# A change to a kernel

A Trainium2 kernel in raw Bass for eight cores. Each change is traced through the code before it is run; then its result is given, and at the end why.

## The inputs

From the reference program:

~~~python
D_MODEL = 1024
BATCH = 1
SEQ = 128
DEPTH = 1
DEC_BATCH = 1
DEC_SEQ = 1024
PAST_LEN = 128
GRID_W = 64
N_ATT_HEADS = 8
ATT_HEAD_DIM = 64
ATT_WIDTH = N_ATT_HEADS * ATT_HEAD_DIM
WIN_ROWS = 8
WIN_COLS = 16
N_ML_HEADS = 4
ML_HEAD_DIM = 128
ML_WIDTH = N_ML_HEADS * ML_HEAD_DIM
MIX_WIDTH = ATT_WIDTH + ML_WIDTH
N_GATES = 4 * N_ML_HEADS
PROJ_WIDTH = 3 * ATT_WIDTH + 4 * ML_WIDTH + N_GATES
ML_CHUNK = 64
D_FF = 2816
CONV_WIDTH = 3
ROPE_THETA = 10000.0
Q_BLOCK = 128
EPS = 1e-6
kernel_name = 'hybrid_natten_mlstm_prefix_dit_step'
_drawn_inputs = setup_inputs
def setup_inputs(seed: int = 0) -> dict:
    key = jax.random.key(seed)
    ks = jax.random.split(key, 26)
    f32 = jnp.float32
    def nrm(k, shape, s=1.0):
        return jax.random.normal(k, shape, f32) * s
    L = DEPTH
    i_bias = nrm(ks[0], (L, 2, 1, N_ML_HEADS), 0.1)
    f_bias = jnp.linspace(3.0, 6.0, N_ML_HEADS, dtype=f32) + nrm(ks[1], (L, 2, 1, N_ML_HEADS), 0.1)
    b_gate = jnp.concatenate([i_bias, f_bias], axis=2).reshape(L, N_GATES)
    return {
        'x_prompt': nrm(ks[2], (BATCH, SEQ, D_MODEL)),
        'x_sample': nrm(ks[3], (DEC_BATCH, DEC_SEQ, D_MODEL)),
        'cache_k': nrm(ks[4], (DEC_BATCH, L, PAST_LEN, N_ATT_HEADS, ATT_HEAD_DIM)),
        'cache_v': nrm(ks[5], (DEC_BATCH, L, PAST_LEN, N_ATT_HEADS, ATT_HEAD_DIM)),
        'state_C': nrm(ks[6], (DEC_BATCH, L, 2, N_ML_HEADS, ML_HEAD_DIM, ML_HEAD_DIM), 0.1),
        'state_n': nrm(ks[7], (DEC_BATCH, L, 2, N_ML_HEADS, ML_HEAD_DIM), 0.1),
        'state_m': nrm(ks[8], (DEC_BATCH, L, 2, N_ML_HEADS), 0.5),
        'c': nrm(ks[9], (DEC_BATCH, D_MODEL)),
        'c_ctx': nrm(ks[10], (D_MODEL,)),
        'w_mod': nrm(ks[11], (L, D_MODEL, 6 * D_MODEL), 0.5 * D_MODEL ** -0.5),
        'b_mod': nrm(ks[12], (L, 6 * D_MODEL), 0.02),
        'norm1_g': 1.0 + nrm(ks[13], (L, D_MODEL), 0.02),
        'norm2_g': 1.0 + nrm(ks[14], (L, D_MODEL), 0.02),
        'w_in': nrm(ks[15], (L, D_MODEL, PROJ_WIDTH), D_MODEL ** -0.5),
        'b_gate': b_gate,
        'q_norm_g': 1.0 + nrm(ks[16], (L, ATT_HEAD_DIM), 0.02),
        'k_norm_g': 1.0 + nrm(ks[17], (L, ATT_HEAD_DIM), 0.02),
        'rpb': nrm(ks[18], (L, N_ATT_HEADS, 2 * WIN_ROWS - 1, 2 * WIN_COLS - 1), 0.1),
        'ml_norm_g': 1.0 + nrm(ks[19], (L, ML_WIDTH), 0.02),
        'w_out': nrm(ks[20], (L, MIX_WIDTH, D_MODEL), MIX_WIDTH ** -0.5),
        'w_up': nrm(ks[21], (L, D_MODEL, 2 * D_FF), D_MODEL ** -0.5),
        'conv_w': nrm(ks[22], (L, CONV_WIDTH, 2 * D_FF), CONV_WIDTH ** -0.5),
        'conv_b': nrm(ks[23], (L, 2 * D_FF), 0.02),
        'w_down': nrm(ks[24], (L, D_FF, D_MODEL), D_FF ** -0.5),
    }
def setup_inputs(seed=0):
    import zlib
    import numpy as np
    out = dict(_drawn_inputs(seed))
    spreads = {}
    factors = {'cache_k': 4.542,
     'cache_v': 3.4,
     'state_C': 8.0,
     'state_n': 8.0,
     'state_m': 8.0,
     'norm2_g': 8.0,
     'q_norm_g': 8.0,
     'k_norm_g': 8.203,
     'rpb': 49.611,
     'ml_norm_g': 25.117,
     'conv_b': 8.0}
    for name, (base, spread) in spreads.items():
        noise = np.random.default_rng([zlib.crc32(name.encode()), seed]).standard_normal(out[name].shape)
        drawn = base * np.exp(spread * noise) if base else spread * noise
        out[name] = __import__('jax').numpy.asarray(drawn.astype(out[name].dtype))
    for name, factor in factors.items():
        out[name] = (out[name] * factor).astype(out[name].dtype)
    return out
~~~

## The kernel

This version passes the check below. Parts that the changes do not touch are left out, as marked.

~~~python
from contextlib import ExitStack
import concourse.bass as bass
from concourse import mybir
F32 = mybir.dt.float32
F32R = mybir.dt.float32r
ALU = mybir.AluOpType
ACT = mybir.ActivationFunctionType
AX = mybir.AxisListType
CORES = 8
P = 128
D = 1024
KT = D // P
CTX = 128
LAT = 1024
GRID_W = 64
GRID_H = LAT // GRID_W
WIN_ROWS, WIN_COLS = 8, 16
AH, AD = 8, 64
# ... lines 19 to 27 left out
BLK = 512
LOG_AND_EXP = "natural_log_exp_and_others"
LATENT_CORES = CORES - 1
STEP = (LAT - 2) // LATENT_CORES
OWN = STEP + 2
NEAR = 5 * P
# ... lines 34 to 37 left out
CTX_AT = OWN - CTX
QT = OWN // 2
KEYS = NEAR + P
# ... lines 41 to 43 left out
DIRS = ((0, 0), (1, RB))
SC1, SH1, G1, SC2, SH2, G2 = range(6)
MOD_BLOCKS = 6 * D // BLK
# ... lines 47 to 54 stand in the diff
        out.extend(("m", b, k) for k in range(KT) for b in blocks)
    def weights(n):
        out.extend(("w", at[0] + i) for i in range(n))
        at[0] += n
    mod(0, 1)
    weights(GATE_N + IN_N // 2)
# ... lines 61 to 75 left out
STREAM = stream_order()
PLACE = {e: n for n, e in enumerate(STREAM)}
SPLITS = sum(1 for e in STREAM if e[0] == "w")
IN_AT = [GATE_N + IN_N * n for n in range(7)]
OUT_AT = GATE_N + 7 * IN_N
# ... lines 81 to 102 stand in the diff
    def __init__(self, eng, sem):
        self.eng, self.sem, self.k = eng, sem, 0
    def wait(self, ins):
        ins.then_inc(self.sem, 1)
        self.k += 1
        self.eng.wait_ge(self.sem, self.k)
class Weights:
# ... lines 110 to 141 stand in the diff
                else:
                    sp.wait_ge(self.mod_used, mod_turn(e[1]) * KT + e[2] + 1)
            sp.dma_start(self.raw_at(2 * q, 2), self.io["stream"][:, 2 * q:2 * q + 2, :]).then_inc(self.raw_in[PAIR_SLOT[q]], 16)
            self.loaded += 1
    def wait_raw(self, eng, e):
        q = PLACE[e] // 2
# ... lines 148 to 184 stand in the diff
    if not first:
        low()
    mm = pe.matmul(out, a[0], b, start=first, stop=last)
    return low() if first else mm
def three(pe, out, a, b, first, last):
    pe.matmul(out, a[0], b[0], start=first, stop=False)
# ... lines 191 to 194 left out
COLS = {}
for _name, _n in (("c", KT), ("b_mod", 6 * KT), ("gains", 2 * KT), ("b_gate", 1), ("qk_gain", 2), ("ml_gain", MH), ("m_init", 1),
                  ("flag", 1), ("edge", 1), ("conv_w", 3 * 2 * FT), ("conv_b", 2 * FT)):
    COLS[_name] = slice(sum(s.stop - s.start for s in COLS.values()), sum(s.stop - s.start for s in COLS.values()) + _n)
# ... lines 199 to 203 left out
def project(nc, io, keep, w, right):
    with ExitStack() as ctx, ExitStack() as far:
        def sb(name, shape, dt=F32):
            return ctx.enter_context(nc.sbuf_tensor(name, shape, dt))
        def ps(name, n):
            return ctx.enter_context(nc.psum_tensor(name, [P, n], F32))
# ... lines 210 to 215 stand in the diff
        keep["v_ml"] = v_ml = space[:, TT * MW:].rearrange("p (t h n) -> p t h n", t=TT, h=MH)
        h_far = far.enter_context(nc.sbuf_tensor("pj_h_far", [P, KT, 2, FAR], F32R, side="right"))
        far.close()
        keep["kT"] = kT = right.enter_context(nc.sbuf_tensor("keysT", [P, HP, KEYS], F32, side="right"))
        keep["v_at"] = v_at = right.enter_context(nc.sbuf_tensor("values", [P, AT, AW], F32, side="right"))
# ... lines 221 to 304 left out
        def _(sp):
            for j in range(4):
                sp.dma_start(xT[:, 2 * j:2 * j + 2, :], io["xT"][:, 2 * j:2 * j + 2, :]).then_inc(x_in[j], 16)
            w.load(sp, PLACE["m", 10, 0] + R)
        @block.gpsimd
        def _(pool):
            link = Links(pool, pool_link)
            def low_far(k):
                pool.wait_ge(far_shifted, k + 1)
                pool.tensor_tensor(h_far[:, k, 1, :], xT[:, k, NEAR:], h_far[:, k, 0, :].bitcast(F32), ALU.subtract).then_inc(h_lo_far, 1)
# ... lines 315 to 318 left out
            pool.wait_ge(w.released, IN_AT[MK] + KT)
            pool.dma_start(kT[:, :, NEAR:], io["cache_kT"]).then_inc(context_in, 16)
            pool.dma_start(v_at[:, NT, :], io["cache_v"]).then_inc(context_in, 16)
            for t in range(NT):
                pool.wait_ge(ak_summed, t + 1)
                link.wait(pool.tensor_scalar(ak_sum[:, t, :], ak_sum[:, t, :], 1.0 / AD, EPS, ALU.mult, ALU.add))
                pool.tensor_tensor(ak_sum[:, t, :], ak_sum[:, t, :], half[:, :], ALU.pow).then_inc(ak_rstd, 1)
            pool.wait_ge(context_in, 32)
        def wait_kv(eng, b, t):
            if t == TT - 1:
                eng.wait_ge(w.released, IN_AT[b] + KT)
            else:
                eng.wait_ge(kv_done, (TT - 1) * (b - MV) + t + 1)
# ... lines 332 to 346 left out
        def wait_tile(eng, b, t, done):
            if t == NT - 1:
                eng.wait_ge(w.released, IN_AT[b] + KT)
            else:
                eng.wait_ge(done, t + 1)
        @block.tensor
        def _(pe):
            def mod_slices(b, ks):
                for k in ks:
                    raw = w.wait_raw(pe, ("m", b, k))
                    pe.matmul(mod_row_bank(b), csilu[:, k:k + 1], raw, start=(k == 0), stop=(k == KT - 1)).then_inc(w.mod_taken, 1)
# ... lines 358 to 432 left out
            first, rest = range(KT // 2), range(KT // 2, KT)
# ... lines 434 to 617 left out
        def _(dve):
# ... lines 619 to 626 left out
            def mod_block(b, ks=range(KT)):
# ... lines 628 to 631 left out
                for k in ks:
                    raw = w.wait_raw(dve, ("m", b, k))
# ... lines 634 to 694 left out
            dve.wait_ge(w.released, GATE_N)
            bias = cols[:, COLS["b_gate"]]
            dve.scalar_tensor_tensor(out=li[:, :], in0=rows[0:RW, :], scalar=bias[0:RW], in1=li[:, :], op0=ALU.add, op1=ALU.add)
            link.wait(dve.tensor_scalar(run[:, :], rows[64:64 + RW, :], bias[64:64 + RW], None, ALU.add))
            dve.scalar_tensor_tensor(out=row_tmp, in0=run[:, :], scalar=-1.0, in1=run[:, :], op0=ALU.mult, op1=ALU.max).then_inc(soft_in, 1)
            dve.wait_ge(soft_out, 1)
            link.wait(dve.scalar_tensor_tensor(out=run[:, :], in0=run[:, :], scalar=0.0, in1=row_tmp, op0=ALU.min, op1=ALU.subtract))
            link.wait(dve.tensor_tensor(lf[:, :], run[:, :], lf[:, :], ALU.mult))
            link.wait(dve.tensor_tensor_scan(run[:, OWN:], lf[:, OWN:], lf[:, OWN:], 0.0, ALU.add, ALU.min))
            dve.tensor_tensor(tiny[:, 1:2], run[:, TOK - 1:TOK], cols[0:RW, COLS["m_init"]], ALU.add)
            link.wait(dve.tensor_tensor(li[:, OWN:], li[:, OWN:], lf[:, OWN:], ALU.subtract))
# ... lines 706 to 710 left out
            dve.tensor_scalar(tiny[:, 3:4], tiny[:, 2:3], -1.0, None, ALU.mult).then_inc(state_m, 1)
# ... lines 712 to 716 left out
            link.wait(dve.tensor_tensor(res[:, 0, :], own[:, 1, :], res[:, 2, :], ALU.subtract))
# ... lines 718 to 762 left out
            def add_own(b, to):
                for c, bank in enumerate(own_banks(b)):
                    dve.wait_ge(own_read, (MQ, MO, AQ).index(b) * 4 + c + 1)
# ... lines 766 to 772 left out
            link.wait(dve.tensor_scalar(q_gain[:, :], cols[:, COLS["qk_gain"]][:, 0:1], AD ** -0.5, None, ALU.mult))
# ... lines 774 to 776 left out
            def scale_ak(t):
# ... lines 778 to 781 left out
                dve.tensor_tensor(heads(ak_norm[t % 2]), heads(token_bank(t)), ak_sum[:, t, :].rearrange("p (h a) -> p h a", a=1).to_broadcast([P, AH, AD]),
                                  ALU.mult).then_inc(ak_scaled, 1)
# ... lines 784 to 790 left out
            link.wait(dve.tensor_tensor(q[:, :, :], q[:, :, :], angles("cos_q", MH), ALU.mult))
            dve.tensor_tensor(flat, flat, q_tmp, ALU.add)
            dve.wait_ge(own_sum, 12)
            dve.tensor_tensor(rms_sq, q_raw, q_raw, ALU.mult).then_inc(rms_in, 1)
# ... lines 795 to 811 left out
UNITS = AH * 2
def mix(nc, io, keep, w):
    with ExitStack() as ctx:
        def sb(name, shape, dt=F32):
            return ctx.enter_context(nc.sbuf_tensor(name, shape, dt))
        def sem(name):
            return ctx.enter_context(nc.semaphore(name))
# ... lines 819 to 824 stand in the diff
        state = sb("mx_state", [P, 2, MH, HD])
        n_rep = [sb(f"mx_n_rep{j}", [P, P]) for j in range(2)]
        k_own = sb("mx_k_own", [P, MH, 2, P])
# ... lines 828 to 835 left out
        bias = [sb(f"mx_bias{j}", [P, KEYS]) for j in range(3)]
# ... lines 837 to 840 left out
        low = sb("mx_low", [P, UNITS])
# ... lines 842 to 877 left out
        summed = sem("mx_summed")
        heads_taken = sem("mx_heads_taken")
        vec_link = sem("mx_vec_link")
# ... lines 881 to 887 stand in the diff
        def row(n):
            return DIRS[n % 2][1] + n // 2
        def bank(pair, n, width):
            return big[pair][:, n % 2 * BLK:n % 2 * BLK + width]
        def score_bank(n):
            return (singles if n == 1 else big[n % 2])[0:QT, 0:KEYS]
        @block.sync
        def _(sp):
            def load_bias(n):
                if n >= 3:
                    sp.wait_ge(biased, n - 2)
                sp.dma_start(bias[n % 3][0:QT, :], io["bias"][n]).then_inc(bias_in[n % 3], 16)
            sp.dma_start(causal[:, :, :, :], io["causal"]).then_inc(causal_in, 16)
            sp.dma_start(state[:, :, :, :], io["start"]).then_inc(start_in, 16)
            for n in range(3):
                load_bias(n)
            sp.dma_start(io["new_k"], kT[:, :, 0:OWN]).then_inc(outs, 16)
            sp.dma_start(io["new_v"], v_at[:, 0:2, :]).then_inc(outs, 16)
            sp.dma_start(io["new_m"], keep["m_out"][:, :]).then_inc(outs, 16)
            ahead = PLACE["m", MOD_BLOCKS - 2, 0] + R
            w.load(sp, ahead // 2 * 2)
            sp.wait_ge(state_done, N)
            sp.dma_start(io["new_state"], state[:, :, :, :]).then_inc(outs, 16)
            for n in range(UNITS):
                if n + 3 < UNITS:
                    load_bias(n + 3)
                w.load(sp, (ahead + sum(m < n for m in MOD_AT)) // 2 * 2)
            w.load(sp, (ahead + 2 * KT) // 2 * 2)
            sp.wait_ge(outs, 64)
        @block.gpsimd
        def _(pool):
            for n in range(N):
                if n >= 2:
                    pool.wait_ge(upd_done, n - 1)
# ... lines 922 to 928 stand in the diff
                if n >= 2:
                    pe.wait_ge(bc_read, n - 1)
# ... lines 931 to 963 left out
            def at_scores(n):
# ... lines 965 to 976 left out
                pe.matmul(out[:, BLK:KEYS], q, kT[:, h // 2, BLK:KEYS], start=True, stop=True).then_inc(scored, 1)
# ... lines 978 to 1029 left out
        def _(act):
            link = Links(act, act_link)
            def spread(n):
# ... lines 1033 to 1035 left out
                act.activation(bc[n % 3][:, :], bank(0, n, NR), ACT.Copy).then_inc(bc_read, 1)
# ... lines 1037 to 1039 left out
            def spread_n(n):
# ... lines 1041 to 1043 left out
                act.activation(n_rep[n % 2][:, :], ones[:, :], ACT.Identity, scale=state[:, n % 2, n // 2, MD:HD]).then_inc(n_done, 1)
            for t in range(2):
                act.wait_ge(turned, t + 1)
                act.activation(k_own[:, :, t, :], one[2 + t][:, :].rearrange("p (h n) -> p h n", h=MH), ACT.Copy).then_inc(turned_read, 1)
# ... lines 1048 to 1053 left out
            def exps(n):
                act.wait_ge(biased, n + 1)
                p = prob[n % 3][0:QT, :]
                act.activation(p, p, ACT.Exp, scale=-1.0, bias=low[0:QT, n:n + 1], accum_out=total[0:QT, n:n + 1]).then_inc(expd, 1)
            def take_probs(n):
# ... lines 1059 to 1061 left out
                act.activation(probT[n % 2], one[n % 2][:, 0:AT * QT].rearrange("p (t n) -> p t n", t=AT), ACT.Copy).then_inc(taken, 1)
# ... lines 1063 to 1067 left out
            for n in range(UNITS + 4):
# ... lines 1069 to 1077 left out
                if n == GATED - 2:
                    act.wait_ge(h_sum_read, 2)
                    link.wait(act.activation(den[:, 0, :, :], den[:, 0, :, :], ACT.Ln, scale=1.0 / MD, bias=keep["eps"][:, 0:1]))
                    act.activation(den[:, 0, :, :], den[:, 0, :, :], ACT.Exp, scale=-0.5).then_inc(h_rstd, 1)
                if n == GATED + 1:
                    act.wait_ge(h_out, 1)
                    act.activation(mixed[:, HP:, 0, :], num[:, 1, :, :], ACT.Copy).then_inc(ml_hi, 1)
        @block.vector
        def _(dve):
# ... lines 1087 to 1097 left out
            def queries(n):
                if n >= 2:
                    dve.wait_ge(nd_done, n - 1)
                dve.tensor_tensor(qw[n % 2][:, :], q_ml[:, n // 2, :], bc[n % 3][:, OWN:2 * OWN], ALU.mult).then_inc(qw_done, 1)
            def new_state(n):
# ... lines 1103 to 1106 left out
                dve.scalar_tensor_tensor(out=c, in0=c, scalar=bc[n % 3][:, 3 * OWN:3 * OWN + 1], in1=one[n % 2][:, 0:HD],
                                         op0=ALU.mult, op1=ALU.add).then_inc(state_done, 1)
# ... lines 1109 to 1113 left out
            def take(n):
# ... lines 1115 to 1118 left out
                link.wait(dve.scalar_tensor_tensor(out=d, in0=out[:, OWN:], scalar=-1.0, in1=bc[n % 3][:, 2 * OWN:3 * OWN], op0=ALU.mult, op1=ALU.max))
                link.wait(dve.tensor_tensor(d, d, out[:, OWN:], ALU.max))
                link.wait(dve.reciprocal(d, d))
                dve.tensor_tensor(num[:, r, h, :], out[:, 0:OWN], d, ALU.mult).then_inc(nd_read, 1)
# ... lines 1123 to 1125 left out
            def add_bias(n):
# ... lines 1127 to 1130 left out
                dve.tensor_tensor_reduce(prob[n % 3][0:QT, :], score_bank(n), bias[n % 3][0:QT, :], -1.0, 3e38, ALU.add, ALU.min,
                                         low[0:QT, n:n + 1]).then_inc(biased, 1)
# ... lines 1133 to 1135 left out
            def mod_slice(j):
                b, k = MOD_BLOCKS - 2 + j // KT, j % KT
                raw = w.wait_raw(dve, ("m", b, k))
# ... lines 1139 to 1143 left out
                else:
                    dve.wait_ge(w.mod_used, mod_turn(b) * KT + k)
                    op = dve.scalar_tensor_tensor(out=a, in0=raw, scalar=keep["csilu"][:, k:k + 1], in1=a, op0=ALU.mult, op1=ALU.add)
                op.then_inc(w.mod_used, 1)
# ... lines 1148 to 1158 left out
            for n in range(UNITS + 4):
# ... lines 1160 to 1163 left out
                if n == 4:
                    take_sums(1)
                if 2 <= n <= UNITS + 1:
# ... lines 1167 to 1174 stand in the diff
                if n == GATED:
                    dve.wait_ge(h_rstd, 1)
                    link.wait(dve.tensor_tensor(num[:, 0, :, :], num[:, 0, :, :], den[:, 0, :, :], ALU.mult))
                    for h in range(MH):
                        g = COLS["ml_gain"].start + h
                        op = dve.scalar_tensor_tensor(out=num[:, 1, h, :], in0=num[:, 0, h, :], scalar=cols[:, g:g + 1], in1=keep["o_gate"][:, h, :],
                                                      op0=ALU.mult, op1=ALU.mult)
                    op.then_inc(h_out, 1)
                if n == GATED + 2:
# ... lines 1184 to 1190 stand in the diff
            return ctx.enter_context(nc.semaphore(name))
        w.grow(nc, ctx)
        cols, modc, mixed = keep["cols"], keep["mod"], keep["mix"]
        xo = sb("fi_x", [P, KT, OWN])
        x1 = sb("fi_x1", [P, KT, OWN])
        sq = xn = y = sb("fi_y", [P, KT, OWN])
        rstd = sb("fi_rstd", [P, OWN])
        gain = sb("fi_gain", [P, KT])
        h2 = sb("fi_h2", [P, KT, 2, OWN], F32R)
# ... lines 1200 to 1205 stand in the diff
        heads_turned = sem("fi_heads_turned")
        heads_hi = sem("fi_heads_hi")
        heads_lo = sem("fi_heads_lo")
        x_in = sem("fi_x_in")
        x1_done = sem("fi_x1_done")
        squared = sem("fi_squared")
        g2_out = sem("fi_g2_out")
        g2_read = sem("fi_g2_read")
        summed = sem("fi_summed")
        rstd_done = sem("fi_rstd_done")
# ... lines 1216 to 1221 stand in the diff
        conv_done = sem("fi_conv_done")
        silu_done = sem("fi_silu_done")
        g_done = sem("fi_g_done")
# ... lines 1225 to 1228 left out
        x1_cols = sem("fi_x1_cols")
# ... lines 1230 to 1232 left out
        block = ctx.enter_context(nc.Block())
        U = UP_BLOCKS
        HALF = KT // 2
        def out_slices(b):
# ... lines 1237 to 1248 stand in the diff
            w.load(sp, len(STREAM))
            for first, end in ((0, 4), (4, 7), (7, KT)):
                sp.wait_ge(y_done, end)
                sp.dma_start(io["y"][:, first:end, :], y[:, first:end, :]).then_inc(y_out, 16)
            sp.wait_ge(y_out, 48)
        @block.gpsimd
        def _(pool):
# ... lines 1256 to 1269 stand in the diff
                at = slice(c * P, c * P + P)
                return pair(pe, out[:, c, 0:2 * OWN], w.parts(i, at), x, first, last)
            for half in range(2):
# ... lines 1273 to 1275 left out
            def by_columns(out, slices, xs, first, done):
                for c in range(4):
                    for n, i in enumerate(slices):
# ... lines 1279 to 1281 left out
                        if c == 3:
                            mm.then_inc(w.released, 1)
                    if c < 3:
                        mm.then_inc(done, 1)
            for n, i in enumerate(out_slices(0)):
# ... lines 1287 to 1291 left out
                mm.then_inc(w.released, 1)
# ... lines 1293 to 1297 left out
            for j in range(KT):
                mm = pe.matmul(banks[1][:, 0, j:j + 1], keep["mod_acc"][j // 4][:, j % 4 * P:(j % 4 + 1) * P], keep["ones"][:, 0:1], start=True, stop=True)
            mm.then_inc(g2_out, 1)
            for b in range(U):
                if b == 1:
                    pe.wait_ge(g2_read, 1)
                if b >= 2:
# ... lines 1305 to 1315 stand in the diff
                rest = FT - KT if d else FT
                for f in range(rest):
                    i = DOWN_AT + d * FT + f
# ... lines 1319 to 1323 left out
                    mm.then_inc(w.released, 1)
            by_columns(banks[(U + 1) % 2], range(SPLITS - KT, SPLITS), lambda n: g[:, rest + n, :, :], False, y_cols)
        @block.scalar
        def _(act):
            link = Links(act, act_link)
            def square(k):
                act.wait_ge(x1_done, k + 1)
                act.activation(sq[:, k, :], x1[:, k, :], ACT.Square).then_inc(squared, 1)
# ... lines 1332 to 1342 stand in the diff
            link.wait(act.activation(rstd[:, :], banks[0][:, 0, 0:OWN], ACT.Ln, scale=1.0 / D, bias=keep["eps"][:, 0:1]))
            act.activation(rstd[:, :], rstd[:, :], ACT.Exp, scale=-0.5).then_inc(rstd_done, 1)
            for k in range(KT):
# ... lines 1346 to 1352 stand in the diff
                    act.wait_ge(u_done, b - 1)
                act.activation(lows[b % 2][:, :, :], banks[b % 2][:, :, OWN:2 * OWN], ACT.Copy).then_inc(lows_read, 1)
            def centre(b):
# ... lines 1356 to 1358 left out
                for c in range(4):
# ... lines 1360 to 1362 left out
                    act.activation(conv[b % 2][:, c, :], u[b % 2][:, c, :], ACT.Identity, scale=cols[:, tap:tap + 1], bias=cols[:, off:off + 1])\
# ... lines 1364 to 1366 left out
                act.activation(conv[b % 2][:, 0:2, :], conv[b % 2][:, 0:2, :], ACT.Silu).then_inc(silu_done, 1)
            def high_g(b):
                act.wait_ge(g_done, b + 1)
# ... lines 1370 to 1383 stand in the diff
            def gated(out, tiles, acc, gate, done, x):
                for part in range(2):
                    for j in tiles:
                        m = mod_at(gate, j)
                        op = dve.scalar_tensor_tensor(out=out[:, j, :], in0=acc[:, j % 4, part * OWN:(part + 1) * OWN], scalar=modc[:, m:m + 1],
                                                      in1=(out if part else x)[:, j, :], op0=ALU.mult, op1=ALU.add)
# ... lines 1390 to 1393 left out
            def gated_by_columns(out, acc, gate, done, x, cols_done, end, beside=lambda k: None):
                for c in range(4):
                    dve.wait_ge(*((cols_done, c + 1) if c < 3 else (w.released, end)))
                    gated(out, [4 + c], acc, gate, done, x)
                    beside(4 + c)
            dve.scalar_tensor_tensor(out=gain[:, :], in0=modc[:, SC2 * KT:(SC2 + 1) * KT], scalar=1.0, in1=cols[:, COLS["gains"]][:, KT:2 * KT],
                                     op0=ALU.add, op1=ALU.mult)
            for half in range(2):
                at = slice(half * QT, (half + 1) * QT)
# ... lines 1403 to 1412 stand in the diff
                m = SH2 * KT + k
# ... lines 1414 to 1419 stand in the diff
                dve.scalar_tensor_tensor(out=xn[:, k, :], in0=x1[:, k, :], scalar=gain[:, k:k + 1], in1=rstd[:, :], op0=ALU.mult, op1=ALU.mult)\
                   .then_inc(x_scaled, 1)
                if k:
                    low_h2(k - 1)
            low_h2(KT - 1)
# ... lines 1425 to 1431 stand in the diff
                    dve.wait_ge(conv_done, 4 * (b - 1))
                dve.tensor_tensor(u[b % 2][:, :, :], banks[b % 2][:, :, 0:OWN], lows[b % 2][:, :, :], ALU.add).then_inc(u_done, 1)
            def sides(b):
                to, x = conv[b % 2], u[b % 2]
                for c in range(4):
                    tap = COLS["conv_w"].start + 3 * ((c // 2) * FT + 2 * b + c % 2)
# ... lines 1438 to 1441 left out
                for c in range(4):
                    tap = COLS["conv_w"].start + 3 * ((c // 2) * FT + 2 * b + c % 2)
                    dve.scalar_tensor_tensor(out=to[:, c, 0:OWN - 1], in0=x[:, c, 1:OWN], scalar=cols[:, tap + 2:tap + 3], in1=to[:, c, 0:OWN - 1],
                                             op0=ALU.mult, op1=ALU.add).then_inc(conv_done, 1)
            def gate(b):
# ... lines 1447 to 1450 left out
                dve.tensor_tensor(gx[b % 2][:, :, :], conv[b % 2][:, 0:2, :], conv[b % 2][:, 2:4, :], ALU.mult).then_inc(g_done, 1)
            for b in range(U):
# ... lines 1453 to 1463 stand in the diff
            gated_by_columns(y, banks[(U + 1) % 2], G2, y_done, x1, y_cols, SPLITS)
def first_slot(core):
    return STEP * core
def token_lists(core):
# ... lines 1468 to 1470 left out
    lo, hi = LAT, 0
    for q in range(a, e):
# ... lines 1473 to 1475 left out
        lo, hi = min(lo, rs * GRID_W + cs), max(hi, (rs + WIN_ROWS - 1) * GRID_W + cs + WIN_COLS)
    lo, hi = min(lo, a), max(hi, e)
    assert hi - lo <= NEAR
    more = NEAR - (hi - lo)
    lo, more = lo - min(more, lo), more - min(more, lo)
    hi += more
    before, after = np.arange(a - 1, -1, -1), np.arange(e, LAT)
    nb, na = a - lo, hi - e
    return np.concatenate([np.arange(a, e), before[:nb], after[:na], before[nb:], after[na:]])
def core_constants(core):
# ... lines 1486 to 1489 left out
    at = np.arange(TOK)
# ... lines 1491 to 1509 left out
    pairs = np.kron(np.eye(2, dtype=f), np.ones((AD, AD), f))
# ... lines 1511 to 1529 left out
        at = np.nonzero((kr >= rs) & (kr < rs + WIN_ROWS) & (kc >= cs) & (kc < cs + WIN_COLS))
# ... lines 1531 to 1535 left out
def lay_out(inp):
# ... lines 1537 to 1543 left out
    order = (1, 0, 2, 4, 3, 5)
# ... lines 1545 to 1550 left out
    for place, first in ((0, 0), (RB, 2 * MH), (64, MH), (64 + RB, 3 * MH)):
# ... lines 1552 to 1572 left out
    for core in range(CORES):
# ... lines 1574 to 1576 left out
        else:
            x = np.zeros((TOK, D), f)
            ctx = a["x_prompt"][0]
            x[CTX_AT:OWN], x[OWN:OWN + CTX], x[OWN + CTX:OWN + 2 * CTX] = ctx, ctx[::-1], ctx
        xT = np.ascontiguousarray(x.T.reshape(KT, P, TOK).transpose(1, 0, 2))
        cols = np.concatenate([by_partition(a["c"][0] if latent else a["c_ctx"]), b_mod, gains, b_gate, qk, by_partition(a["ml_norm_g"][0]),
# ... lines 1583 to 1589 left out
def program(nc, io):
    with ExitStack() as ctx, ExitStack() as right:
        keep = {}
        def keeping(name, shape, dt=F32, to=ctx):
            keep[name] = to.enter_context(nc.sbuf_tensor("keep_" + name, shape, dt))
# ... lines 1595 to 1611 left out
def kernel(**inputs):
# ... lines 1613 to 1632 left out
    ctx = got[LATENT_CORES]
# ... lines 1634 to 1638 left out
~~~

## The check

Each version is built for the chip and then run in the instruction-level simulator with its race detector on. The run must end, and the outputs must be finite and agree with the reference within bounds. A version can fail by a data race, a semaphore race, a deadlock, NaN or inf, wrong values, a read of memory that it has not written, or a refusal by the build. The simulator fills memory that was never written with NaN and refuses most reads of bytes that still belong to an earlier tile.

## Change 1, to the kernel above

~~~diff
--- before.py
+++ after.py
@@ -47,8 +47,9 @@
 GATE_N, IN_N, UP_BLOCKS, DOWN_N = 2, KT, 2 * FF // BLK, FT
 MV, MK, MQ, MO, AQ, AK, AV = range(7)
 MOD_ON_TENSOR = (1, 3)
-S, S_LATE = 9, 19
-R, R_LATE = 12, 18
+S, S_MIX, S_END = 9, 10, 14
+R, R_END = 12, 26
+WHOLE = (KT - 2, KT - 1)
 def stream_order():
     out, at = [], [0]
     def mod(*blocks):
@@ -81,22 +82,32 @@
 UP_AT = OUT_AT + 2 * KT
 OUT_ORDER = [*range(HP, KT), *range(HP)]
 DOWN_AT = UP_AT + UP_BLOCKS * KT
-SPLIT_LATE = OUT_AT + S
-RAW_LATE = (PLACE["w", SPLIT_LATE] + R) // 2 * 2
-def slots(first, later, change, n):
-    order = list(range(first, later)) + [(change + j) % first for j in range(first)]
-    return [i % first if i < change else order[(i - change) % later] for i in range(n)]
-SPLIT_SLOT = slots(S, S_LATE, SPLIT_LATE, SPLITS)
-PAIR_SLOT = slots(R // 2, R_LATE // 2, RAW_LATE // 2, (len(STREAM) + 1) // 2)
+def pair_slots(pairs, grow):
+    slot, before, fresh, oldest, made = [], [], [], [], 0
+    for q in range(pairs):
+        for at, n in grow:
+            if q == at:
+                fresh.extend(range(made, n))
+                made = n
+        before.append(None if fresh else oldest.pop(0))
+        slot.append(fresh.pop(0) if fresh else slot[before[q]])
+        oldest.append(q)
+    return slot, before
+def whole(i):
+    return UP_AT <= i < DOWN_AT and (i - UP_AT) % KT in WHOLE
+LATE_PAIRS = [i for i in range(OUT_AT, SPLITS, 2) if not whole(i)]
+def late_turn(i):
+    return LATE_PAIRS.index(i - i % 2)
+RAW_END = (PLACE["w", OUT_AT + S_MIX] + R) // 2
+PAIR_SLOT, PAIR_BEFORE = pair_slots((len(STREAM) + 1) // 2, ((0, R // 2), (RAW_END, R_END // 2)))
+LATE_SLOT, LATE_BEFORE = pair_slots(len(LATE_PAIRS), ((0, S_MIX // 2), (S_MIX // 2, S_END // 2)))
 def mod_at(part, k):
     return k // 4 * 2 * 4 + part * 4 + k % 4 if part in (SC1, SH1) else part * KT + k
 MOD_ON_VECTOR = [b for b in range(MOD_BLOCKS) if b not in MOD_ON_TENSOR]
 def mod_turn(b):
     return (MOD_ON_TENSOR if b in MOD_ON_TENSOR else MOD_ON_VECTOR).index(b)
-def high_on_vector(i):
-    return OUT_AT <= i < SPLIT_LATE or i >= SPLIT_LATE and i % 8 in (2, 6)
-def low_on_pool(i):
-    return OUT_AT <= i < SPLIT_LATE or i % 2 == 1 and (i >= OUT_AT or i < GATE_N + KT)
+def early_on_pool(i):
+    return i % 2 == 1 and i < GATE_N + KT
 def count(which, i, value=True):
     return sum(1 for j in range(i + 1) if which(j) == value)
 class Links:
@@ -110,32 +121,45 @@
     def __init__(self, nc, ctx, io):
         self.io = io
         self.raw = ctx.enter_context(nc.sbuf_tensor("raw_slices", [P, R, BLK], F32))
+        sem = lambda name: ctx.enter_context(nc.semaphore(name))
+        self.raw_in = [sem(f"raw_in{j}") for j in range(R_END // 2)]
+        self.mod_used, self.mod_taken = sem("mod_used"), sem("mod_taken")
+        self.hi_act = sem("hi_act")
+        self.lo_dve, self.lo_pool = sem("lo_dve"), sem("lo_pool")
+        self.late_hi, self.late_lo = sem("late_hi"), sem("late_lo")
+        self.released = sem("released")
+        self.more = ExitStack()
+        self.loaded = 0
+    def early(self, nc, ctx):
         self.hi = ctx.enter_context(nc.sbuf_tensor("high_slices", [P, S, BLK], F32R))
         self.lo = ctx.enter_context(nc.sbuf_tensor("low_slices", [P, S, BLK], F32R))
-        sem = lambda name: ctx.enter_context(nc.semaphore(name))
-        self.raw_in = [sem(f"raw_in{j}") for j in range(R_LATE // 2)]
-        self.mod_used, self.mod_taken = sem("mod_used"), sem("mod_taken")
-        self.hi_act, self.hi_dve = sem("hi_act"), sem("hi_dve")
-        self.lo_dve, self.lo_pool = sem("lo_dve"), sem("lo_pool")
-        self.released = sem("released")
-        self.loaded = 0
+    def late(self, nc):
+        more = self.more.enter_context
+        self.late_parts = [[more(nc.sbuf_tensor(name, [P, S_MIX, BLK], F32R)) for name in ("late_high_slices", "late_low_slices")]]
     def grow(self, nc, ctx):
-        self.raw_more = ctx.enter_context(nc.sbuf_tensor("more_raw_slices", [P, R_LATE - R, BLK], F32))
-        self.hi_more = ctx.enter_context(nc.sbuf_tensor("more_high_slices", [P, S_LATE - S, BLK], F32R))
-        self.lo_more = ctx.enter_context(nc.sbuf_tensor("more_low_slices", [P, S_LATE - S, BLK], F32R))
+        self.raw_more = ctx.enter_context(nc.sbuf_tensor("more_raw_slices", [P, R_END - R, BLK], F32))
+        self.late_parts.append([ctx.enter_context(nc.sbuf_tensor(name, [P, S_END - S_MIX, BLK], F32R)) for name in ("more_high_slices", "more_low_slices")])
     def raw_at(self, place, n=1):
         at = 2 * PAIR_SLOT[place // 2] + place % 2
         ring, at = (self.raw, at) if at < R else (self.raw_more, at - R)
         return ring[:, at:at + n, :] if n > 1 else ring[:, at, :]
+    def late_pair(self, q):
+        at = 2 * LATE_SLOT[q]
+        (hi, lo), at = (self.late_parts[0], at) if at < S_MIX else (self.late_parts[1], at - S_MIX)
+        return hi[:, at:at + 2, :], lo[:, at:at + 2, :]
     def parts(self, i, cols=slice(0, BLK)):
-        at = SPLIT_SLOT[i]
-        return (self.hi[:, at, cols], self.lo[:, at, cols]) if at < S else (self.hi_more[:, at - S, cols], self.lo_more[:, at - S, cols])
+        if i < OUT_AT:
+            return self.hi[:, i % S, cols], self.lo[:, i % S, cols]
+        hi, lo = self.late_pair(late_turn(i))
+        return hi[:, i % 2, cols], lo[:, i % 2, cols]
     def load(self, sp, until):
         while 2 * self.loaded < min(until, len(STREAM)):
             q = self.loaded
-            before = 2 * q - (R if 2 * q < RAW_LATE else R_LATE)
-            for e in STREAM[max(before, 0):max(before + 2, 0)]:
-                if e[0] == "w":
+            before = PAIR_BEFORE[q]
+            for e in [] if before is None else STREAM[2 * before:2 * before + 2]:
+                if e[0] == "w" and whole(e[1]):
+                    sp.wait_ge(self.released, e[1] + 1)
+                elif e[0] == "w":
                     self.wait_low(sp, e[1])
                 elif e[1] in MOD_ON_TENSOR:
                     sp.wait_ge(self.mod_taken, mod_turn(e[1]) * KT + e[2] + 1)
@@ -148,37 +172,42 @@
         eng.wait_ge(self.raw_in[PAIR_SLOT[q]], 16 * PAIR_SLOT[:q + 1].count(PAIR_SLOT[q]))
         return self.raw_at(PLACE[e])
     def wait_low(self, eng, i):
-        pool = low_on_pool(i)
-        eng.wait_ge(self.lo_pool if pool else self.lo_dve, count(low_on_pool, i, pool))
-    def high(self, eng, i):
-        raw = self.wait_raw(eng, ("w", i))
-        before = i - (S if i < SPLIT_LATE else S_LATE)
-        if before >= 0:
-            eng.wait_ge(self.released, before + 1)
-        if high_on_vector(i):
-            eng.tensor_copy(self.parts(i)[0], raw).then_inc(self.hi_dve, 1)
+        if i >= OUT_AT:
+            eng.wait_ge(self.late_lo, late_turn(i) + 1)
         else:
-            eng.activation(self.parts(i)[0], raw, ACT.Copy).then_inc(self.hi_act, 1)
-    def low(self, eng, i):
-        vec = high_on_vector(i)
-        eng.wait_ge(self.hi_dve if vec else self.hi_act, count(high_on_vector, i, vec))
-        hi, lo = self.parts(i)
-        eng.tensor_tensor(lo, self.raw_at(PLACE["w", i]), hi.bitcast(F32), ALU.subtract)\
-           .then_inc(self.lo_pool if low_on_pool(i) else self.lo_dve, 1)
+            pool = early_on_pool(i)
+            eng.wait_ge(self.lo_pool if pool else self.lo_dve, count(early_on_pool, i, pool))
     def act(self, act, slices):
         for i in slices:
-            if not high_on_vector(i):
-                self.high(act, i)
+            raw = self.wait_raw(act, ("w", i))
+            if i >= S:
+                act.wait_ge(self.released, i - S + 1)
+            act.activation(self.parts(i)[0], raw, ACT.Copy).then_inc(self.hi_act, 1)
+    def low(self, eng, i):
+        eng.wait_ge(self.hi_act, i + 1)
+        hi, lo = self.parts(i)
+        return eng.tensor_tensor(lo, self.raw_at(PLACE["w", i]), hi.bitcast(F32), ALU.subtract)
     def dve(self, dve, slices):
         for i in slices:
-            if high_on_vector(i):
-                self.high(dve, i)
-            if not low_on_pool(i):
-                self.low(dve, i)
+            if not early_on_pool(i):
+                self.low(dve, i).then_inc(self.lo_dve, 1)
     def pool(self, pool, slices):
         for i in slices:
-            if low_on_pool(i):
-                self.low(pool, i)
+            if early_on_pool(i):
+                self.low(pool, i).then_inc(self.lo_pool, 1)
+    def wait_late(self, eng, q):
+        self.wait_raw(eng, ("w", LATE_PAIRS[q]))
+        if LATE_BEFORE[q] is not None:
+            eng.wait_ge(self.released, LATE_PAIRS[LATE_BEFORE[q]] + 2)
+        return self.late_pair(q)[0], self.raw_at(PLACE["w", LATE_PAIRS[q]], 2)
+    def late_act(self, act, pairs):
+        for q in pairs:
+            act.activation(*self.wait_late(act, q), ACT.Copy).then_inc(self.late_hi, 1)
+    def late_low(self, eng, pairs):
+        for q in pairs:
+            eng.wait_ge(self.late_hi, q + 1)
+            hi, lo = self.late_pair(q)
+            eng.tensor_tensor(lo, self.raw_at(PLACE["w", LATE_PAIRS[q]], 2), hi.bitcast(F32), ALU.subtract).then_inc(self.late_lo, 1)
 def pair(pe, out, a, b, first, last):
     n = out.shape[1] // 2
     low = lambda: pe.matmul(out[:, 0:n], a[1], b[:, 0, :], start=False, stop=False)
@@ -210,6 +239,7 @@
         def sem(name):
             return ctx.enter_context(nc.semaphore(name))
         cols, mats, modc = keep["cols"], keep["mats"], keep["mod"]
+        w.early(nc, ctx)
         space = right.enter_context(nc.sbuf_tensor("tokens", [P, TT * (MW + MH * HD)], F32, side="right"))
         xT = space[:, 0:KT * TOK].rearrange("p (k n) -> p k n", k=KT)
         keep["k_ml"] = k_ml = space[:, 0:TT * MW].rearrange("p (t n) -> p t n", t=TT)
@@ -819,6 +849,7 @@
         cols, mats, ones, pick = keep["cols"], keep["mats"], keep["ones"], keep["pick"]
         ident = mats[:, MATS["ident"]]
         k_ml, v_ml, q_ml, kT, v_at, qT, rows, w_cols = (keep[n] for n in ("k_ml", "v_ml", "q_ml", "kT", "v_at", "qT", "rows", "w_cols"))
+        w.late(nc)
         mixed = keep["mix"]
         NR = 3 * OWN + 2
         causal = sb("mx_causal", [P, 2, 2, OWN])
@@ -881,7 +912,7 @@
         act_link = sem("mx_act_link")
         block = ctx.enter_context(nc.Block())
         N = 2 * MH
-        PRE = range(OUT_AT, OUT_AT + S)
+        PRE = range(S_MIX // 2)
         GATED = 9
         MOD_AT = [*range(2, KT + 2), *range(GATED + 1, GATED + 1 + KT)]
         PRE_FROM = 10
@@ -922,7 +953,7 @@
                 h, r = n // 2, row(n)
                 pool.tensor_tensor(kw[n % 2][:, :, :], k_ml[:, 1:TT, h * MD:(h + 1) * MD],
                                    w_cols[:, 0:TT - 1, r:r + 1].to_broadcast([P, TT - 1, MD]), ALU.mult).then_inc(kw_done, 1)
-            w.pool(pool, PRE)
+            w.late_low(pool, PRE)
         @block.tensor
         def _(pe):
             def spread(n):
@@ -1167,8 +1198,8 @@
                     invert(n - 2)
                 if n in MOD_AT:
                     mod_slice(MOD_AT.index(n))
-                if PRE_FROM <= n < PRE_FROM + S:
-                    w.dve(dve, [PRE[n - PRE_FROM]])
+                if PRE_FROM <= n < PRE_FROM + len(PRE):
+                    dve.tensor_copy(*w.wait_late(dve, n - PRE_FROM)).then_inc(w.late_hi, 1)
                 if n == 0:
                     dve.wait_ge(nd_read, N)
                     dve.tensor_tensor(num[:, 0, :, :], num[:, 0, :, :], num[:, 1, :, :], ALU.add).then_inc(both, 1)
@@ -1184,7 +1215,7 @@
                     dve.wait_ge(ml_hi, 1)
                     dve.tensor_tensor(mixed[:, HP:, 1, :], num[:, 1, :, :], mixed[:, HP:, 0, :].bitcast(F32), ALU.subtract)
 def finish(nc, io, keep, w):
-    with ExitStack() as ctx:
+    with w.more, ExitStack() as ctx:
         def sb(name, shape, dt=F32):
             return ctx.enter_context(nc.sbuf_tensor(name, shape, dt))
         def sem(name):
@@ -1200,6 +1231,7 @@
         lows = [sb(f"fi_lows{j}", [P, 4, OWN]) for j in range(2)]
         u = [sb(f"fi_u{j}", [P, 4, OWN]) for j in range(2)]
         conv = [sb(f"fi_conv{j}", [P, 4, OWN]) for j in range(2)]
+        h2_whole = sb("fi_h2_whole", [P, len(WHOLE), OWN])
         gx = [sb(f"fi_gx{j}", [P, 2, OWN]) for j in range(2)]
         g = sb("fi_g", [P, FT, 2, OWN], F32R)
         banks = [ctx.enter_context(nc.psum_tensor(f"fi_acc{j}", [P, 4, BLK], F32)) for j in range(2)]
@@ -1216,6 +1248,7 @@
         x_scaled = sem("fi_x_scaled")
         h2_hi = sem("fi_h2_hi")
         h2_lo = sem("fi_h2_lo")
+        h2_set = sem("fi_h2_set")
         lows_read = sem("fi_lows_read")
         u_done = sem("fi_u_done")
         centred = sem("fi_centred")
@@ -1237,12 +1270,10 @@
             return range(OUT_AT + b * KT, OUT_AT + (b + 1) * KT)
         def turned_bank(half):
             return banks[1][:, half, 0:HP * QT].rearrange("p (h n) -> p h n", h=HP)
-        def next_slices(b):
-            return range(UP_AT + (b + 2) * KT, UP_AT + (b + 3) * KT)
-        LATE = range(UP_AT + (U + 2) * KT, SPLITS)
-        EARLY = range(OUT_AT + S, UP_AT + 2 * KT)
-        def after_column(k):
-            return EARLY[KT + 2 * (k - HALF):KT + 2 * (k - HALF + 1)] if HALF <= k < KT - 2 else []
+        def next_pairs(b):
+            return [late_turn(i) for i in range(UP_AT + (b + 2) * KT, UP_AT + (b + 3) * KT, 2) if not whole(i)]
+        EARLY = [*range(S_MIX // 2, late_turn(UP_AT)), *next_pairs(-2), *next_pairs(-1)]
+        LATE = range(late_turn(DOWN_AT + 2 * KT), len(LATE_PAIRS))
         @block.sync
         def _(sp):
             sp.dma_start(xo[:, :, :], io["x_own"]).then_inc(x_in, 16)
@@ -1256,14 +1287,8 @@
             def low_g(b):
                 pool.wait_ge(g_hi, b + 1)
                 pool.tensor_tensor(g[:, 2 * b:2 * b + 2, 1, :], gx[b % 2][:, :, :], g[:, 2 * b:2 * b + 2, 0, :].bitcast(F32), ALU.subtract).then_inc(g_lo, 1)
-            w.pool(pool, EARLY)
             for b in range(U):
-                w.pool(pool, next_slices(b)[:HALF])
-                if b:
-                    low_g(b - 1)
-                w.pool(pool, next_slices(b)[HALF:])
-            low_g(U - 1)
-            w.pool(pool, LATE)
+                low_g(b)
         @block.tensor
         def _(pe):
             def rank(out, i, c, x, first, last):
@@ -1305,11 +1330,16 @@
                     pe.wait_ge(u_done, b - 1)
                 for k in range(KT):
                     i = UP_AT + b * KT + k
-                    w.wait_low(pe, i)
                     if b == 0:
                         pe.wait_ge(h2_lo, k + 1)
-                    for c in range(4):
-                        mm = rank(banks[b % 2], i, c, h2[:, k, :, :], k == 0, k == KT - 1)
+                    if whole(i):
+                        raw = w.wait_raw(pe, ("w", i))
+                        for c in range(4):
+                            mm = pe.matmul(banks[b % 2][:, c, 0:OWN], raw[:, c * P:(c + 1) * P], h2_whole[:, WHOLE.index(k), :], start=False, stop=(k == KT - 1))
+                    else:
+                        w.wait_low(pe, i)
+                        for c in range(4):
+                            mm = rank(banks[b % 2], i, c, h2[:, k, :, :], k == 0, False)
                     mm.then_inc(w.released, 1)
             for d in range(2):
                 pe.wait_ge(u_done, U - 1 + d)
@@ -1332,11 +1362,10 @@
             for half in range(2):
                 act.wait_ge(heads_turned, half + 1)
                 act.activation(mixed[:, 0:HP, 0, half * QT:(half + 1) * QT], turned_bank(half), ACT.Copy).then_inc(heads_hi, 1)
-            w.act(act, EARLY[:KT])
+            w.late_act(act, EARLY[:6])
             for k in range(HALF):
                 square(k)
             act.preload_act_table_set("natural_log")
-            w.act(act, EARLY[KT:2 * KT - 2])
             for k in range(HALF, KT):
                 square(k)
             act.wait_ge(summed, 1)
@@ -1346,7 +1375,9 @@
                 m = SH2 * KT + k
                 act.wait_ge(x_scaled, k + 1)
                 act.activation(h2[:, k, 0, :], xn[:, k, :], ACT.Identity, bias=modc[:, m:m + 1]).then_inc(h2_hi, 1)
-            w.act(act, EARLY[2 * KT - 2:])
+                if k in WHOLE:
+                    act.activation(h2_whole[:, WHOLE.index(k), :], xn[:, k, :], ACT.Identity, bias=modc[:, m:m + 1]).then_inc(h2_set, 1)
+            w.late_act(act, EARLY[6:])
             def take_lows(b):
                 act.wait_ge(w.released, UP_AT + (b + 1) * KT)
                 if b >= 2:
@@ -1370,14 +1401,14 @@
                 act.activation(g[:, 2 * b:2 * b + 2, 0, :], gx[b % 2][:, :, :], ACT.Copy).then_inc(g_hi, 1)
             for b in range(U):
                 take_lows(b)
-                w.act(act, next_slices(b)[:HALF])
+                w.late_act(act, next_pairs(b)[:1])
                 if b:
                     high_g(b - 1)
                 centre(b)
-                w.act(act, next_slices(b)[HALF:])
+                w.late_act(act, next_pairs(b)[1:])
                 silu(b)
             high_g(U - 1)
-            w.act(act, LATE)
+            w.late_act(act, LATE)
         @block.vector
         def _(dve):
             link = Links(dve, vec_link)
@@ -1403,10 +1434,11 @@
                 dve.wait_ge(heads_hi, half + 1)
                 dve.tensor_tensor(mixed[:, 0:HP, 1, at], turned_bank(half), mixed[:, 0:HP, 0, at].bitcast(F32), ALU.subtract).then_inc(heads_lo, 1)
             dve.wait_ge(x_in, 16)
-            w.dve(dve, EARLY[:KT])
+            w.late_low(dve, EARLY[:4])
             dve.wait_ge(w.released, OUT_AT + KT)
             gated(x1, range(4), banks[0], G1, x1_done, xo)
-            gated_by_columns(x1, banks[1], G1, x1_done, xo, x1_cols, OUT_AT + 2 * KT, lambda k: w.dve(dve, after_column(k)))
+            w.late_low(dve, EARLY[4:6])
+            gated_by_columns(x1, banks[1], G1, x1_done, xo, x1_cols, OUT_AT + 2 * KT)
             dve.wait_ge(x1_done, KT)
             dve.wait_ge(rstd_done, 1)
             def low_h2(k):
@@ -1414,6 +1446,10 @@
                 dve.wait_ge(h2_hi, k + 1)
                 link.wait(dve.scalar_tensor_tensor(out=h2[:, k, 1, :], in0=xn[:, k, :], scalar=modc[:, m:m + 1], in1=h2[:, k, 0, :].bitcast(F32),
                                                    op0=ALU.add, op1=ALU.subtract))
+                if k in WHOLE:
+                    dve.wait_ge(h2_set, WHOLE.index(k) + 1)
+                    pad = h2_whole[:, WHOLE.index(k), CTX_AT - 1:CTX_AT]
+                    dve.tensor_scalar(pad, pad, cols[:, COLS["edge"]], None, ALU.mult)
                 pad = h2[:, k, :, CTX_AT - 1:CTX_AT]
                 dve.tensor_scalar(pad, pad.bitcast(F32), cols[:, COLS["edge"]], None, ALU.mult).then_inc(h2_lo, 1)
             for k in range(KT):
@@ -1425,7 +1461,7 @@
             dve.wait_ge(g2_out, 1)
             at = slice(G2 * KT, (G2 + 1) * KT)
             dve.tensor_tensor(modc[:, at], banks[1][:, 0, 0:KT], cols[:, COLS["b_mod"]][:, at], ALU.add).then_inc(g2_read, 1)
-            w.dve(dve, EARLY[KT + 4:])
+            w.late_low(dve, EARLY[6:])
             def add_lows(b):
                 dve.wait_ge(lows_read, b + 1)
                 if b >= 2:
@@ -1453,11 +1489,11 @@
                 add_lows(b)
                 if b:
                     gate(b - 1)
-                w.dve(dve, next_slices(b)[:HALF])
+                w.late_low(dve, next_pairs(b)[:2])
                 sides(b)
-                w.dve(dve, next_slices(b)[HALF:])
+                w.late_low(dve, next_pairs(b)[2:])
             gate(U - 1)
-            w.dve(dve, LATE)
+            w.late_low(dve, LATE)
             dve.wait_ge(w.released, DOWN_AT + FT)
             dve.wait_ge(g2_read, 1)
             gated(y, range(4), banks[U % 2], G2, y_done, x1)
~~~

### Trace

1. The hunks, in order.
   - Constants: rings become `S, S_MIX, S_END = 9, 10, 14` and `R, R_END = 12, 26`, with `WHOLE` = (6, 7).
   - Tables: `pair_slots` gives a slot and a predecessor per pair. `whole`, `late_turn` and `early_on_pool` replace the older engine choice.
   - `Weights`: `early`, `late` and `grow` split the buffers. Semaphores `late_hi` and `late_lo` are added, `hi_dve` is removed, and `raw_in` has 13 entries.
   - Split methods: the early split stays per slice; `late_act` and `late_low` work by pairs.
   - `project` calls `w.early`; `mix` calls `w.late`.
   - `mix`: `PRE` is `range(5)` in pairs. Pool does the lows; the vector engine does one pair copy per iteration from n = 10.
   - `finish`: adds `w.more`, `h2_whole` and `h2_set`, new `EARLY`/`LATE` lists, plain fp32 matmuls for slices 6 and 7, and leaves Pool only `low_g`.

2. Constants. FT = 2816/128 = 22 and UP_BLOCKS = 11. OUT_AT = 2 + 56 = 58, UP_AT = 74, DOWN_AT = 74 + 88 = 162, SPLITS = 162 + 44 = 206. OWN = 146 + 2 = 148. `LATE_PAIRS` starts 58, 60, ..., 72, 74, 76, 78, 82, because 80 is whole.

3. `pair_slots` for the raw ring. At q = 0 `fresh` is 0 to 5, so six pairs have `before` None. From q = 6 on, `oldest.pop(0)` yields q - 6 until RAW_END. RAW_END is (place of slice 68 + 12)/2; there slots 6 to 12 become fresh, after which the oldest pairs are reused. A slot and its predecessor always agree. Below RAW_END the ring still holds only 12 slices.

4. Space. Early high and low take 9 x 2 KiB x 2 = 36 KiB, now only in `project`. `mix` holds 40 KiB. `finish` held 36 + 12 + 40 = 88 KiB before and now holds 40 + 28 + 16 = 84 KiB plus 1184 bytes. Growth is small in `mix`, +4 KiB, and its total cannot be formed. `late` comes ahead of `mx_causal`, so leaving `mix` frees what was allocated after it.

5. Stream order around the last mod blocks. Lines 61 to 75 are left out, but the loader shows the layout. Let p = `PLACE["m", MOD_BLOCKS - 2, 0]`. `project` ends having loaded up to p + 12. `mix` then loads `(ahead + sum(m < n for m in MOD_AT)) // 2 * 2` with ahead = p + 12: one more place for each mod slice the vector engine has consumed, and finally `ahead + 2 * KT`. That accounting fits places p to p + 15 holding blocks 10 and 11 in order and slice 58 at p + 16. An interleaved order of the two blocks would not fit: j = 6 would sit at p + 12 and wait for block 11's first slice, consumed only at n = 10. The exact order remains an inference from these lines.

6. MOD_AT is 2..9 then 10..17, so mod slice j is consumed at n = j + 2. Could the new copy at n = 10 + q ask for a raw pair too early? The pair for q is at p + 16 + 2q. Its predecessor in the six-pair ring is p + 4 + 2q, which is mod slices 4 + 2q and 5 + 2q. The loader waits for both, by `sp.wait_ge` on the mod count of each entry, and the later is consumed at n = 7 + 2q.

   | q | vector engine at n | needs mod slices | consumed by n |
   |---|---|---|---|
   | 0 | 10 | 4, 5 | 7 |
   | 1 | 11 | 6, 7 | 9 |
   | 2 | 12 | 8, 9 | 11 |
   | 3 | 13 | 10, 11 | 13 |
   | 4 | 14 | 12, 13 | 15 |

   For q = 3 the consumption at n = 13 comes first in the iteration, since `mod_slice` precedes the `PRE_FROM` test. For q = 4 it does not come first: mod slice 13 belongs to n = 15.

7. Following q = 4. At n = 14 the vector engine runs `mod_slice(12)`, then `dve.tensor_copy(*w.wait_late(dve, 4))`. `wait_late` calls `self.wait_raw(eng, ("w", LATE_PAIRS[q]))`, slice 66, place p + 24, and blocks until that DMA has landed. In its loop sync reaches at most n = 15, count 13, so `(p + 25) // 2 * 2` = p + 24, which excludes this pair. The last call, up to p + 28, must first wait for `mod_used` to cover slices 12 and 13. Slice 13 is issued by the same vector queue, one iteration later. The Trainium skill calls the vector queue strict FIFO, so nothing behind the wait can run. Sync waits for the vector engine and the vector engine waits for sync.

8. Does something else free that slot? RAW_END lies at place p + 38, so p + 24 is still in the six-pair ring and has `before` = p + 12. The spare slots exist only from p + 38. The earlier code took one slice per iteration from 10 to 18, so slice 66 came at n = 18, after slice 13 at n = 15. The cycle is new, and it stands if step 5's layout does.

9. Bias gating on sync: `load_bias(n + 3)` last happens at n = 12 with `biased` >= 13, which the vector engine reaches before n = 14. It neither causes nor prevents the stop.

10. Whole matmuls. `raw[:, c * P:(c + 1) * P]` is fp32 [128, 128] and `h2_whole[:, ...]` is fp32 [128, 148], both in SBUF. Output `banks[..][:, c, 0:OWN]` stays in one bank and accumulates onto the group that k = 0 started. Columns OWN to 2*OWN get no `stop=True`; the PSUM page says the last flag has no observable effect and a synchronised partial read is allowed. Raw reuse waits for `released` at slice + 1, attached to the fourth matmul. The order closes.

11. `h2_whole` data. Scalar writes it and increments `h2_set`; the vector engine waits for that, scales the pad column, then its later `h2` pad op increments `h2_lo`, on which PE waits. The two vector ops run in queue order, though completion of the first before the increment of the second rests on in-order completion. The skill describes a pipeline drain between vector ops but warns that it does not make a same-engine read safe. The reader here is PE, so this is a weaker possible concern, met after step 7.

12. Late slots in `finish`. EARLY is pairs 5 to 13. Pairs 5 and 6 take fresh slots; pair 7 follows pair 0 and waits for `released` 60; pair 10 follows pair 3 and waits for 66, which PE reaches in the first output half. Pairs 11 to 13 wait for 68, 70 and 72. `next_pairs(9)` and `next_pairs(10)` give four down pairs each, and LATE starts where they end. Order of `late_hi` and `late_lo` increments is sequential across blocks. No second cycle shows.

13. Weighing. The cycle in step 7 involves no timing choice: with the inferred stream layout every schedule stops in `mix` at n = 14, before `finish` is reached. The pad increment of step 11 is only possible and comes later. The remaining doubt is the left-out part of `stream_order`. The forecast is a deadlock: the vector engine waits for raw slices 66 and 67 while sync waits for mod slice 13.

Verdict before the run: it deadlocks (chance of passing: 17 in 100).

### Result

The version deadlocked.

~~~text
DeadlockException: Deadlock detected!
simulate(): machine quiescent with 9 timeline(s) still parked — deadlock:
  Core 0: DVE waits for SP, SP waits for DVE.
  Core 0: DVE is stuck at I-3464 (TensorCopy, kernel.py:1202): raw_in3 (Sem103) is 208 and must be >= 224. SP I-2438 (DMACopy, kernel.py:168) would add 16, but SP is stuck at it; 5 more instructions would add to it.
  Core 0: SP is stuck at I-2438 (DMACopy, kernel.py:168): mod_used (Sem113) is 77 and must be >= 78. DVE I-3473 (TensorScalarPtr, kernel.py:1177) would add 1, but comes 6 instructions after I-3464, where DVE is stuck; 2 more instructions would add to it.
  Core 0: ACT is stuck at I-3135 (Activation, kernel.py:1088): mx_biased (Sem200) is 15 and must be >= 16. DVE I-5872 (ISA, kernel.py:1162) would add 1, but comes 3 instructions after I-3464, where DVE is stuck.
  Core 0: PL is stuck at I-2468 (TensorTensor, kernel.py:210): late_hi (Sem118) is 4 and must be >= 5. ACT I-5042 (Activation, kernel.py:205) would add 1, but comes 23 instructions after I-3135, where ACT is stuck; 58 more instructions would add to it.
  Core 0: PE is stuck at I-2930 (EventSemaphore, just before kernel.py:1028): mx_taken (Sem204) is 13 and must be >= 14. ACT I-3138 (Activation, kernel.py:1093) would add 1, but comes 2 instructions after I-3135, where ACT is stuck; 2 more instructions woul
~~~

## Trying a fix

Step 7 found this. DVE stops at kernel.py:1202, `raw_in3` 208 of 224; SP waits for `mod_used` 78, held at 77 because mod slice 13 comes at n = 15. `PRE_FROM = 10` asks for pair 4 one iteration early; starting at 11 puts its copy after `mod_slice`.

~~~diff
--- before.py
+++ after.py
@@ -916,5 +916,5 @@
         GATED = 9
         MOD_AT = [*range(2, KT + 2), *range(GATED + 1, GATED + 1 + KT)]
-        PRE_FROM = 10
+        PRE_FROM = 11
         def row(n):
             return DIRS[n % 2][1] + n // 2
~~~

Pair q is now copied at n = 11 + q. Its load needs mod slices 4 + 2q and 5 + 2q, the later used at n = 7 + 2q; for q = 4 both meet at n = 15, where `mod_slice` comes first. No count or space changes. The remaining risk lies in `finish`, not yet reached: the `stop` flags beside `h2_whole` and its pad write. The ring waits there close when counted. Chance of passing: 82 in 100.

The patched version passed the check.

The run confirms that starting the pair copies at n = 11 removes the circular wait, and that `finish`, with its `stop` flags and `h2_whole`, passes the check; the patched version was not run on a chip. It cures the fault and keeps the whole change. It gives up one iteration of head start for all five pairs, although only pair 4 needs it: moving that pair alone, to n = 15 behind `mod_slice`, is another place to mend.

## Why change 1 failed

The rule comes from the code: in `load`, the DMA that refills a ring slot first waits until the entries of `PAIR_BEFORE` are used. A use that the copy's own in-order queue issues has to stand before the copy there; here the use of mod slice 13 stood behind the copy of pair 4. Before the change one slice went per iteration, so slice 66 came at n = 18, behind mod slice 13 at n = 15. A chip would hang too, since the vector queue is strict FIFO by the Trainium skill (not run).

The trace in hindsight. Steps 6 and 7 decided it, and both hold. Step 5 inferred the stream order from the loader because the lines of `stream_order` are left out; the ring slot and the counts in the message fit that layout. Step 11 left open the increment of `h2_lo` behind the `h2_whole` pad write. The patched version still has those lines, and the check accepts them; on a chip that is not run. Step 4 could not form the space total; the failing and the patched version both built.

To carry over. When a copy that waits on a shared ring moves to another turn, as here from single slices to pairs, recompute for each turn which earlier entries its refill waits for. Each use of those that the copy's own in-order queue issues must come before the copy, and a use on another engine must not itself depend on the copy.
